# A change to a kernel

A Trainium2 kernel in raw Bass. Each change is traced through the code before it is run; then its result is given, and at the end why.

## The inputs

From the reference program:

~~~python
D_MODEL = 1024
BATCH = 1
SEQ = 512
DEPTH = 2
CHUNK = 64
HEAD_DIM = 64
CONV_WIDTH = 4
ROPE_THETA = 10000.0
EPS = 1e-6
N_BRANCH = 4
LRU_WIDTH = D_MODEL
LRU_BLOCKS = D_MODEL // HEAD_DIM
LRU_BLOCK = LRU_WIDTH // LRU_BLOCKS
LRU_C = 8.0
SSD_WIDTH = D_MODEL
SSD_HEAD_DIM = 64
SSD_HEADS = SSD_WIDTH // SSD_HEAD_DIM
SSD_GROUPS = 2
SSD_STATE = 128
SSD_CONV_CH = SSD_WIDTH + 2 * SSD_GROUPS * SSD_STATE
SWA_HEADS = D_MODEL // HEAD_DIM
SWA_KV_HEADS = 4
SWA_WIDTH = SWA_HEADS * HEAD_DIM
SWA_KV_WIDTH = SWA_KV_HEADS * HEAD_DIM
WINDOW = 128
WINDOW_CHUNKS = WINDOW // CHUNK
DIFF_HEADS = D_MODEL // (2 * HEAD_DIM)
DIFF_WIDTH = DIFF_HEADS * 2 * HEAD_DIM
Q_BLOCK = 128
IN_SIZES = (LRU_WIDTH, LRU_WIDTH,
            SSD_WIDTH, SSD_CONV_CH, SSD_HEADS,
            SWA_WIDTH, SWA_KV_WIDTH, SWA_KV_WIDTH, SWA_WIDTH,
            DIFF_WIDTH, DIFF_WIDTH, DIFF_WIDTH, DIFF_WIDTH,
            N_BRANCH * D_MODEL)
D_IN = sum(IN_SIZES)
~~~

The reference program's inputs, by name, type and shape:

~~~text
x: float32 [1, 512, 1024]
pre_norm_g: float32 [2, 1024]
w_in: float32 [2, 1024, 15376]
b_merge: float32 [2, 4096]
lru_conv_w: float32 [2, 4, 1024]
lru_conv_b: float32 [2, 1024]
lru_w_r: float32 [2, 16, 64, 64]
lru_b_r: float32 [2, 1024]
lru_w_i: float32 [2, 16, 64, 64]
lru_b_i: float32 [2, 1024]
lru_lambda: float32 [2, 1024]
ssd_conv_w: float32 [2, 4, 1536]
ssd_conv_b: float32 [2, 1536]
ssd_dt_bias: float32 [2, 16]
ssd_a_log: float32 [2, 16]
ssd_d: float32 [2, 16]
ssd_norm_g: float32 [2, 1024]
swa_sinks: float32 [2, 16]
diff_lq1: float32 [2, 64]
diff_lk1: float32 [2, 64]
diff_lq2: float32 [2, 64]
diff_lk2: float32 [2, 64]
diff_norm_g: float32 [2, 128]
w_branch: float32 [2, 4, 1024, 1024]
w_out: float32 [2, 1024, 1024]
post_norm_g: float32 [2, 1024]
~~~

## The kernel

This version passes the check below. Parts that the changes do not touch are left out, as marked.

~~~python
import math
from contextlib import ExitStack
import numpy as np
import concourse.bass as bass
from concourse import mybir
F32 = mybir.dt.float32
F16 = mybir.dt.float16
BF16 = mybir.dt.bfloat16
ACT = mybir.ActivationFunctionType
ALU = mybir.AluOpType
AX = mybir.AxisListType.X
P = 128
D = 1024
S = 512
L = 2
KT = D // P
ST = S // P
HD = 64
PW = 256
EPS = 1e-6
WS = 64.0
IWS = 1.0 / WS
NS = 2
NB = 2
# ... lines 25 to 31 left out
PANELS = []
# ... lines 33 to 54 left out
SLOT = {(k, i): p for p, (k, i, _, _) in enumerate(PANELS)}
# ... lines 56 to 64 left out
TURN_OF = {SLOT[("conv", _i)] + (2 if _i == 8 else 1): _i for _i in (8, 0, 2, 4, 6)}
SWA0 = SLOT[("qc", 0)] + 3
DIFF0 = SLOT[("qd", 0)] + 5
DIFF_END = {DIFF0 + 4 * h + 4: h for h in range(4)}
CONV_SLOTS = [p for p in range(NP) if PANELS[p][0] in ("xa", "conv")]
# ... lines 70 to 75 stand in the diff
    "df_or": 32, "df_s": 32, "df_sq": 4, "df_y": 8, "dt_raw": 1, "dta16_ready": 1, "dta_ready": 1, "dve_free": 92,
    "fin_ss": 4, "fin_sum": 4, "first_cols": 2, "first_hi": 2, "first_in": 16, "first_lo": 2, "first_par": 3,
    "first_turned": 1, "gate_ready": 32, "h_hi": 16, "h_lo": 16, "hi_done": 79, "lam_e": 2, "lo_done": 79,
    "load0": 624, "lru_a2": 8, "lru_beta": 4, "lru_bw": 8, "lru_gates": 8, "lru_par": 1, "lru_v": 8, "lru_vv": 8,
    "lru_w": 8, "lru_ww": 8, "lru_y": 8, "m_acc": 24, "m_hi": 8, "m_lo": 8, "out_sq": 8, "pool_chain": 8,
    "post_in": 16, "pre_ss": 4, "rope_dma": 832, "rope_done": 13, "rope_hi": 26, "rope_lo": 26, "rope_sin": 13,
    "rope_stack": 576, "rows_in": 16, "second_in": 16, "sp_exp": 1, "sp_in": 1, "ssd_T": 8, "ssd_exp": 8, "ssd_g": 8,
    "ssd_mt": 8, "ssd_norm": 2, "ssd_out": 8, "ssd_read": 8, "ssd_ss": 2, "ssd_st": 6, "ssd_tri": 16, "ssd_x": 8,
    "ssd_y": 8, "step_in": 16, "sw_T": 16, "sw_Ta": 16, "sw_e": 16, "sw_m": 16, "sw_n": 16, "sw_o": 16, "sw_s": 16,
# ... lines 85 to 92 stand in the diff
    if PANELS[p][0] == "ga":
        return 8, 15
    if p in SSD_END:
        return 8, 9
# ... lines 97 to 107 left out
def dve_frees(tile):
    return sum(freed_by_vector(t) for t in range(tile + 1))
# ... lines 110 to 112 left out
    return sum(PANELS[t // 2][0] in ("ga", "z", "gc", "gd", "mg") for t in range(tile))
# ... lines 114 to 117 left out
    return sum(PANELS[t // 2][0] in ("ga", "z", "gc", "gd") for t in range(tile + 1))
def conv_tiles(p):
    return 2 * sum(q < p for q in CONV_SLOTS)
K_ID, K_TRI, K_ONES, K_COS, K_SIN = 0, 128, 256, 384, 896
K_KEPT = 1408
K_STRICT, K_ML, K_MR, K_N = 1408, 1536, 1664, 1920
A_G, A_BM, A_CW, A_CB, A_BR, A_BI, A_LAM, A_N = 0, 8, 40, 72, 80, 88, 96, 104
B_CW, B_CB, B_NG, B_DG, B_N = 0, 48, 60, 68, 69
R_DTB, R_AL, R_D, R_SINK, R_LQ, R_LI, R_N = 0, 16, 32, 48, 64, 320, 322
def program(nc, x, w_in, w_branch, w_out, w_r, w_i, cols_a, cols_b, rows, post_g, consts, out):
    ctx = ExitStack()
    with ctx:
        def sb(name, shape, dt=F32):
            return ctx.enter_context(nc.sbuf_tensor(name, shape, dt))
        xres = sb("xres", [P, ST, D])
        hT = sb("hT", [P, 2, KT, S], F16)
        M = sb("M", [P, 8, S])
        ys = sb("ys", [P, 2, 4096])
        X = sb("X", [P, 11264])
        Y = sb("Y", [P, 8416])
        stage = sb("stage", [P, NS, KT, PW])
        wsp = sb("wsp", [P, NB, 2, KT, PW], F16)
        G = sb("G", [P, 2, S])
        T = sb("T", [P, 1024])
        K = sb("K", [P, K_KEPT])
        rowp = sb("rowp", [P, R_N])
        colA = sb("colA", [P, A_N])
# ... lines 145 to 148 left out
        small = sb("small", [P, 141])
        taps = sb("taps", [P, 80])
        PS = ctx.enter_context(nc.psum_tensor("PS", [P, 8, 512], F32))
        ident, tri, ones = (K[:, a:a + P] for a in (K_ID, K_TRI, K_ONES))
# ... lines 153 to 189 left out
        dtw = Y[:, 2048:2176].rearrange("p (k n) -> p k n", k=KT)
        dtws = Y[:, 2176:2304].bitcast(F16).rearrange("p (h k n) -> p h k n", h=2, k=KT)
# ... lines 192 to 206 left out
        pg = Y[:, 0:1024]
        Mseq = M[:, :, :].rearrange("p a b -> p (a b)").rearrange("p (s n) -> p s n", s=ST)
        rowsA, rowsB = X[0:A_N, 8192:8192 + P], X[0:B_N, 8192 + P:8192 + 2 * P]
        wo = X[:, 0:8192].bitcast(F16).rearrange("p (h k n) -> p h k n", h=2, k=KT)
        ss, rin = small[:, 0:4], small[:, 88:92]
# ... lines 212 to 219 left out
        eps = small[:, 68:69]
        nlam, ng2 = small[:, 69:70], small[:, 70:71]
        sp4, nsp4 = small[:, 72:80], small[:, 80:88]
        lsum = small[:, 102:104]
        part = small[:, 8:16].rearrange("p (q u) -> p q u", q=ST)
        nss, nrin = small[:, 4:8], small[:, 104:108]
        eps64 = small[:, 108:109]
# ... lines 227 to 233 stand in the diff
                 "pool_chain", "xn_T", "h_hi", "h_lo", "dt_raw", "sp_in", "sp_exp", "dta_ready", "cs_done",
                 "cs_ready", "dec_ready", "lru_par", "conv_first", "lru_gates", "lru_a", "lru_v", "lru_w", "lru_a2",
                 "lru_vv", "lru_ww", "lru_beta", "lru_bw", "lru_y", "y_hi", "y_lo", "conv_tanh", "conv_silu",
                 "xt_done", "xt_read", "rope_dma", "rope_sin", "rope_done", "rope_hi", "rope_lo", "rope_stack",
# ... lines 238 to 242 left out
        s = {n: ctx.enter_context(nc.semaphore(n)) for n in kept + names}
        load = [s["load0"], s["load1"]]
        x_in = [s["x_in0"], s["x_in1"], s["x_in2"], s["x_in3"]]
        early, late = slice(0, 3 * P), slice(3 * P, S)
# ... lines 247 to 250 left out
        def panel_source(p, of_layer):
            kind, i, which, c0 = PANELS[p]
            if which == "in":
                src = w_in[of_layer:of_layer + 1, :, c0:c0 + PW]
            elif which == "br":
                src = w_branch[of_layer * 4 + i // 4:of_layer * 4 + i // 4 + 1, :, c0:c0 + PW]
            else:
                src = w_out[of_layer:of_layer + 1, :, c0:c0 + PW]
            return src.rearrange("a (k p) n -> p (a k) n", p=P)
# ... lines 260 to 262 left out
        def load_step(sp, of_layer):
            sp.dma_start(dtw, w_in[of_layer:of_layer + 1, :, C_DT:C_DT + 16].rearrange("a (k p) n -> p (a k) n", p=P))\
                .then_inc(s["step_in"], 16)
# ... lines 266 to 268 left out
        def load_first(sp, of_layer):
            load_columns(sp, of_layer)
            sp.dma_start(stage[:, 0], panel_source(0, of_layer)).then_inc(s["first_in"], 16)
            load_step(sp, of_layer)
        def load_second(sp, of_layer):
            load_rows(sp, of_layer)
# ... lines 275 to 280 stand in the diff
            pe.transpose(PS[:, 5, 0:B_N], rowsB, ident[0:B_N, 0:B_N]).then_inc(s["first_turned"], 1)
        def start_columns(act, layer):
            act.wait_ge(s["first_turned"], at("first_turned", 1, layer))
            act.activation(colA[:, :], PS[:, 4, 0:A_N], ACT.Copy).then_inc(s["first_cols"], 1)
            act.activation(colB[:, :], PS[:, 5, 0:B_N], ACT.Copy).then_inc(s["first_cols"], 1)
        def start_scalar(act, layer):
            act.wait_ge(s["first_in"], at("first_in", 16, layer))
            act.activation(wsp[:, 0, 0], stage[:, 0], ACT.Copy, scale=WS).then_inc(s["first_hi"], 1)
            act.wait_ge(s["step_in"], at("step_in", 16, layer))
            act.activation(dtws[:, 0], dtw, ACT.Copy, scale=WS).then_inc(s["first_hi"], 1)
        def second_scalar(act, layer):
            act.wait_ge(s["second_in"], at("second_in", 16, layer))
            act.activation(wsp[:, 1, 0], stage[:, 1], ACT.Copy, scale=WS).then_inc(s["hi_done"], 1)
        def low_half(dve, part16, whole):
            return dve.scalar_tensor_tensor(out=part16[:, 1].rearrange("p k n -> p (k n)"), in0=whole.rearrange("p k n -> p (k n)"),
                                            scalar=WS, in1=part16[:, 0].rearrange("p k n -> p (k n)"),
                                            op0=ALU.mult, op1=ALU.subtract)
        def start_vector(dve, layer):
            dve.wait_ge(s["first_hi"], at("first_hi", 1, layer))
            low_half(dve, wsp[:, 0], stage[:, 0]).then_inc(s["first_lo"], 1)
            dve.wait_ge(s["first_hi"], at("first_hi", 2, layer))
            low_half(dve, dtws, dtw).then_inc(s["first_lo"], 1)
        def start_parameters(dve, layer):
            dve.wait_ge(s["first_cols"], at("first_cols", 2, layer))
            dve.tensor_scalar(halfA[:, :], colA[:, :], 0.5, None, ALU.mult).then_inc(s["first_par"], 1)
            dve.tensor_scalar(tapsA, colA[:, A_CW:A_CW + 32], IWS, None, ALU.mult).then_inc(s["first_par"], 1)
            dve.tensor_scalar(tapsB, colB[:, B_CW:B_CW + 48], IWS, None, ALU.mult).then_inc(s["first_par"], 1)
        def second_vector(dve, layer):
            dve.wait_ge(s["hi_done"], at("hi_done", 1, layer))
            low_half(dve, wsp[:, 1], stage[:, 1]).then_inc(s["lo_done"], 1)
        def turned_hi(act, layer, last):
            for k in range(KT):
                act.wait_ge(s["xn_T"], at("xn_T", KT * last + k + 1, layer))
                act.activation(hT[:, 0, k, late if last else early], turned_at(k, last), ACT.Copy, scale=colA[:, A_G + k:A_G + k + 1])\
                    .then_inc(s["h_hi"], 1)
        def turned_lo(dve, layer, last):
            for k in range(KT):
                dve.wait_ge(s["h_hi"], at("h_hi", KT * last + k + 1, layer))
                tokens = late if last else early
                dve.scalar_tensor_tensor(out=hT[:, 1, k, tokens], in0=turned_at(k, last), scalar=colA[:, A_G + k:A_G + k + 1],
                                         in1=hT[:, 0, k, tokens], op0=ALU.mult, op1=ALU.subtract).then_inc(s["h_lo"], 1)
        block_guard = nc.Block()
        block = block_guard.__enter__()
        @block.sync
# ... lines 325 to 336 stand in the diff
            def one_layer(layer, nxt):
                def load_panel(n):
                    if n == NS:
                        sp.wait_ge(s["first_lo"], at("first_lo", 1, layer))
                    if n > NS:
                        sp.wait_ge(s["lo_done"], at("lo_done", n - NS, layer))
                    sp.dma_start(stage[:, n % NS], panel_source(LOADS[n], layer)).then_inc(load[n % NS], 16)
# ... lines 344 to 371 left out
                sp.dma_start(pg, post_g[layer:layer + 1].rearrange("a b n -> (a b) n").to_broadcast([P, D]))\
                    .then_inc(s["post_in"], 16)
# ... lines 374 to 386 left out
        def _(pe):
            pe.wait_ge(s["consts_in"], 16)
            start_tensor(pe, 0)
            def one_layer(layer, nxt):
                def mm(o, a, b, start, stop):
                    return pe.matmul(o, a, b, start=start, stop=stop, skip_group_check=True)
                def wait_bank(tile):
                    if tile < 4 and layer > 0:
                        pe.wait_ge(s["dve_free"], at("dve_free", dve_frees(2 * NP - 4 + tile), layer - 1))
                    if tile >= 4:
                        if freed_by_vector(tile - 4):
                            pe.wait_ge(s["dve_free"], at("dve_free", dve_frees(tile - 4), layer))
# ... lines 399 to 423 left out
                def tile_product(p, u):
                    b = p % NB
                    tile = 2 * p + u
                    hi, lo = operand(p)
                    if u == 0 and p <= OUT0:
                        pe.wait_ge(s["lo_done"], at("lo_done", LOAD_OF[p] if p < OUT0 else NP - 1, layer))
                        pe.wait_ge(s["hi_done"], at("hi_done", LOAD_OF[p] if p < OUT0 else NP - 1, layer))
                    wait_bank(tile)
                    bank = PS[:, tile % 4]
                    if p >= OUT0:
                        q, half = p - OUT0, slice(S * u, S * u + S)
                        for k in range(KT):
                            if nxt and q == ST - 1 and u == 1 and 2 <= k < 6:
                                turn(nxt, 2 * k - 4)
                                turn(nxt, 2 * k - 3)
                            if q == 0 and u == 0:
                                pe.wait_ge(s["m_lo"], at("m_lo", k + 1, layer))
                            a, al = hi[:, k, q * P:q * P + P], lo[:, k, q * P:q * P + P]
                            mm(bank, a, wo[:, 0, k, half], k == 0, False)
                            mm(bank, a, wo[:, 1, k, half], False, False)
                            last = mm(bank, al, wo[:, 0, k, half], False, k == KT - 1)
                    elif PANELS[p][0] in ("z", "vc", "vd"):
                        for h in range(2):
                            q = 2 * u + h
                            o = bank[:, PW * h:PW * h + PW]
                            for k in range(KT):
                                if k % 2 == 0:
                                    beside(p, 8 * u + 4 * h + k // 2)
                                a, al = hi[:, k, q * P:q * P + P], lo[:, k, q * P:q * P + P]
                                mm(o, a, wsp[:, b, 0, k, :], k == 0, False)
                                mm(o, a, wsp[:, b, 1, k, :], False, False)
                                last = mm(o, al, wsp[:, b, 0, k, :], False, k == KT - 1)
                    else:
                        for k in range(KT):
                            beside(p, 8 * u + k)
                            wh, wl = wsp[:, b, 0, k, P * u:P * u + P], wsp[:, b, 1, k, P * u:P * u + P]
                            mm(bank, wh, hi[:, k, :], k == 0, False)
                            mm(bank, wh, lo[:, k, :], False, False)
                            last = mm(bank, wl, hi[:, k, :], False, k == KT - 1)
                    last.then_inc(s["tile_done"], 1)
# ... lines 464 to 540 left out
                def between(p):
                    if p == 0:
                        pe.wait_ge(s["first_lo"], at("first_lo", 2, layer))
                        for q in range(ST):
                            for k in range(KT):
                                o = PS[:, 4, 16 * q:16 * q + 16]
                                mm(o, hT[:, 0, k, q * P:q * P + P], dtws[:, 0, k, :], k == 0, False)
# ... lines 548 to 554 stand in the diff
                        mm(PS[:, 6, 0:64], ones, d, True, True).then_inc(s["cs_done"], 1)
                    if p in SSD_SLOT:
                        q = SSD_SLOT.index(p)
                        g, c = divmod(q, 4)
                        pe.wait_ge(s["ssd_mt"], at("ssd_mt", q + 1, layer))
                        pe.wait_ge(s["ssd_x"], at("ssd_x", q + 1, layer))
                        for j in range(8):
                            mm(PS[:, 4, HD * j:HD * j + HD], est[:, j, :], xdt[:, j, :], True, True)
                        if c > 0:
                            pe.wait_ge(s["ssd_st"], at("ssd_st", 3 * g + c, layer))
                            last = mm(PS[:, 6, :], CT[:, g, c * P:c * P + P], state.rearrange("p j n -> p (j n)"), True, True)
                        if c < 3:
                            last = mm(PS[:, 5, :], Bseq[:, c, g * P:g * P + P], xw.rearrange("p j n -> p (j n)"), True, True)
                        last.then_inc(s["ssd_out"], 1)
                    if DIFF0 <= p < DIFF0 + 16:
                        for e in range(2):
                            n = 2 * (p - DIFF0) + e
                            pe.wait_ge(s["df_a"], at("df_a", n + 1, layer))
                            for b in range(n % 4 + 1):
                                last = pe.transpose(PS[:, 4 + 2 * e, P * b:P * b + P], dA[:, e, P * b:P * b + P], ident)
                            last.then_inc(s["df_T"], 1)
                def local_out(p):
                    if SWA0 < p <= SWA0 + 8:
                        for e in range(2):
# ... lines 579 to 583 left out
                            for c in range(2):
                                keys = (vC if c else vE)[:, i, HD * j:HD * j + HD]
                                for t in range(2):
                                    o = PS[HD * t:HD * t + HD, 5 + 2 * e, 0:PW].rearrange("p (u n) -> p u n", u=2)[:, :, HD * c:HD * c + HD]
                                    last = mm(o, keys, sPT[:, e, 2 * c:2 * c + 2, HD * t:HD * t + HD], True, True)
                            last.then_inc(s["sw_o"], 1)
                def gates(p):
                    if p > 0 and PANELS[p - 1][0] == "ga":
                        for u in range(2):
# ... lines 593 to 598 stand in the diff
                                pe.wait_ge(s["lru_v"], at("lru_v", t - 1, layer))
                            pe.wait_ge(s["dve_free"], at("dve_free", dve_frees(2 * SLOT[("xa", t // 2)] + u), layer))
                            mm(PS[:, 4 + 2 * u, :], wbd[:, t, 0, :], cbuf[:, u, :], True, True)
                            mm(PS[:, 5 + 2 * u, :], wbd[:, t, 1, :], cbuf[:, u, :], True, True).then_inc(s["lru_gates"], 1)
                def middle(p):
                    if p in TURN_OF:
                        i = TURN_OF[p]
                        for u in range(2):
                            n = [8, 0, 2, 4, 6].index(i) * 2 + u
                            pe.wait_ge(s["conv_silu"], at("conv_silu", conv_tiles(SLOT[("conv", i)]) - 8 + 1 + u, layer))
                            if n == 0:
                                pe.wait_ge(s["lru_w"], at("lru_w", 8, layer))
# ... lines 611 to 644 left out
                def turn(of, k):
                    if k == 0:
                        pe.wait_ge(s["xn_ready"], at("xn_ready", 3, of))
                        pe.wait_ge(s["first_cols"], at("first_cols", 2, of))
                    if k >= 4:
                        pe.wait_ge(s["h_lo"], at("h_lo", k - 3, of))
                    for q in range(3):
                        last = pe.transpose(turned_at(k, 0)[:, P * q:P * q + P], Mseq[:, q, k * P:k * P + P], ident)
                    last.then_inc(s["xn_T"], 1)
                def turn_last(k):
                    if k == 0:
# ... lines 656 to 666 stand in the diff
                            turn_last(k + 2)
                        o = PS[:, 2 * p + u, tokens]
                        wh, wl = wsp[:, p, 0, k, P * u:P * u + P], wsp[:, p, 1, k, P * u:P * u + P]
                        mm(o, wh, hT[:, 0, k, tokens], k == 0, False)
                        mm(o, wh, hT[:, 1, k, tokens], False, False)
# ... lines 672 to 692 stand in the diff
                        start_tensor(pe, nxt)
                    before(p)
                    tile_product(p, 0)
                    tile_product(p, 1)
# ... lines 697 to 699 left out
        def _(act):
            def square_x(q):
                act.wait_ge(x_in[q], 16)
                act.activation(ys[:, 0, D * q:D * q + D], xres[:, q, :], ACT.Square, accum_out=nss[:, q:q + 1])\
                    .then_inc(s["first_ss"], 1)
# ... lines 705 to 719 stand in the diff
                    chain[0] += 1
                    ins.then_inc(s["act_chain"], 1)
                    act.wait_ge(s["act_chain"], chain[0])
                def split_hi(n):
# ... lines 724 to 726 left out
                    if NB <= p < OUT0:
                        act.wait_ge(s["tile_done"], at("tile_done", 2 * (p - NB + 1), layer))
                    act.activation(split_part(p, 0), stage[:, n % NS], ACT.Copy, scale=WS).then_inc(s["hi_done"], 1)
                def copy(o, i, scale=1.0):
                    return act.activation(o, i, ACT.Copy, scale=scale)
                def evacuate(p, u):
# ... lines 733 to 735 left out
                    act.wait_ge(s["tile_done"], at("tile_done", tile + 1, layer))
                    if kind in ("ga", "z", "gc", "gd", "mg"):
                        n = gate_writes(tile)
                        if n >= 2:
                            act.wait_ge(s["dve_free"], at("dve_free", dve_frees(gate_user(n - 2)), layer))
                        if kind == "mg":
                            bm = halfA[:, A_BM + 2 * i + u:A_BM + 2 * i + u + 1]
                            act.activation(G[:, u], bank, ACT.Tanh, scale=0.5 * IWS, bias=bm).then_inc(s["act_free"], 1)
                        else:
                            act.activation(G[:, u], bank, ACT.Tanh, scale=0.5 * IWS).then_inc(s["gate_ready"], 1)
# ... lines 746 to 807 left out
                def before(p):
# ... lines 809 to 813 left out
                    if p > 0 and PANELS[p - 1][0] == "ga":
                        j = PANELS[p - 1][1]
                        act.wait_ge(s["lru_par"], at("lru_par", 1, layer))
                        for u in range(2):
# ... lines 818 to 822 left out
                            act.activation(vbuf[:, u, :], rbuf[:, u, :], ACT.Tanh, scale=sp4[:, t:t + 1], bias=sp4[:, t:t + 1])\
                                .then_inc(s["lru_v"], 1)
                            act.activation(rbuf[:, u, :], rbuf[:, u, :], ACT.Exp, scale=nsp8[:, t:t + 1], bias=nsp8[:, t:t + 1])\
                                .then_inc(s["lru_a2"], 1)
                            act.activation(wbuf[:, u, :], PS[:, 5 + 2 * u], ACT.Tanh, scale=0.5, bias=halfA[:, A_BI + t:A_BI + t + 1])\
                                .then_inc(s["lru_w"], 1)
                    if p > 0 and PANELS[p - 1][0] == "conv":
                        for u in range(2):
                            n = conv_tiles(p - 1) + u
                            act.wait_ge(s["dve_free"], at("dve_free", dve_frees(2 * (p - 1) + u), layer))
                            if n - 8 >= 2:
                                act.wait_ge(s["conv_silu"], at("conv_silu", n - 8 - 1, layer))
                            act.activation(rbuf[:, u, :], cbuf[:, u, :], ACT.Tanh, scale=0.5).then_inc(s["conv_tanh"], 1)
                    if SWA0 <= p < SWA0 + 8:
                        for e in range(2):
# ... lines 838 to 842 left out
                            act.activation(sd[:, e], sd[:, e], ACT.Exp).then_inc(s["sw_e"], 1)
                    if p in DIFF_END:
                        mean = dss[:, DIFF_END[p] % 2]
                        act.wait_ge(s["df_or"], at("df_or", 8 * DIFF_END[p] + 8, layer))
                        act.activation(mean, mean, ACT.Sqrt, scale=1.0 / P, bias=eps).then_inc(s["df_sq"], 1)
                def between(p):
                    if p > 0 and PANELS[p - 1][0] == "ga":
                        j = PANELS[p - 1][1]
                        act.wait_ge(s["lru_vv"], at("lru_vv", 2 * j + 2, layer))
                        act.activation(vbuf, vbuf, ACT.Sqrt).then_inc(s["lru_beta"], 1)
                    if p == 0:
# ... lines 854 to 865 stand in the diff
                        link(act.activation(cdec.rearrange("p c j -> p (c j)"), PS[:, 6, 0:64], ACT.Exp))
                        act.activation(dend.rearrange("p c j -> p (c j)"), dend.rearrange("p c j -> p (c j)"), ACT.Exp)\
                            .then_inc(s["dec_ready"], 1)
                    if DIFF0 <= p < DIFF0 + 16:
                        for e in range(2):
                            n = 2 * (p - DIFF0) + e
                            nk = (n % 4 + 1) * P
                            act.wait_ge(s["df_T"], at("df_T", n + 1, layer))
                            if n >= 2:
                                act.wait_ge(s["df_o"], at("df_o", n - 1, layer))
                            copy(dPT[:, e, 0:nk], PS[:, 4 + 2 * e, 0:nk]).then_inc(s["df_Tr"], 1)
                def middle(p):
                    if p - 1 in DIFF_END:
                        h2 = DIFF_END[p - 1]
                        for u in range(2):
                            act.wait_ge(s["df_y"], at("df_y", 2 * h2 + u + 1, layer))
                            if h2 == 0 and u == 0:
                                act.wait_ge(s["tile_done"], at("tile_done", 2 * (SLOT[("br", 7)] + 1), layer))
# ... lines 884 to 931 left out
                                act.wait_ge(s["tile_done"], at("tile_done", 2 * (SLOT[("br", 3)] + 1), layer))
# ... lines 933 to 938 left out
                                act.wait_ge(s["tile_done"], at("tile_done", 2 * (SLOT[("br", 11)] + 1), layer))
                            copy(Y_HI[0][:, 2 * i + u, :], M[:, 2 * i + u, :], 1.0 / P).then_inc(s["m_hi"], 1)
                for p in range(NP):
# ... lines 942 to 954 left out
                    if p >= OUT0:
                        q = p - OUT0
                        act.wait_ge(s["fin_sum"], at("fin_sum", q + 1, layer))
                        act.activation(ss[:, q:q + 1], ss[:, q:q + 1], ACT.Sqrt, scale=1.0 / D, bias=eps64).then_inc(s["fin_ss"], 1)
                        if nxt:
                            act.wait_ge(s["x_new"], at("x_new", q + 1, layer))
                            link(act.activation(ys[:, 1, D * q:D * q + D], xres[:, q, :], ACT.Square, accum_out=nss[:, q:q + 1]))
                            act.activation(nss[:, q:q + 1], nss[:, q:q + 1], ACT.Sqrt, scale=1.0 / D, bias=eps).then_inc(s["pre_ss"], 1)
# ... lines 963 to 972 left out
        def _(dve):
            def scale_x(q):
                dve.wait_ge(s["first_ss"], 2 * q + 2)
                dve.reciprocal(nrin[:, q:q + 1], nss[:, q:q + 1]).then_inc(s["first_rin"], 1)
                dve.wait_ge(s["first_rin"], q + 1)
# ... lines 978 to 991 stand in the diff
            dve.tensor_copy(masks[:, :], Y[:, P:4 * P])
            dve.tensor_copy(tri16, tri).then_inc(s["tables_cast"], 1)
            chain = [0]
            def one_layer(layer, nxt):
# ... lines 996 to 999 left out
                def stt(o, a, c, b, op0, op1):
                    return dve.scalar_tensor_tensor(out=o, in0=a, scalar=c, in1=b, op0=op0, op1=op1)
                def tt(o, a, b, op):
                    return dve.tensor_tensor(o, a, b, op)
                def split_lo(n):
                    p = LOADS[n]
                    dve.wait_ge(s["hi_done"], at("hi_done", n, layer))
                    stt(split_part(p, 1), stage[:, n % NS], WS, split_part(p, 0), ALU.mult, ALU.subtract).then_inc(s["lo_done"], 1)
                def convolve(u, bank, taps, col, step):
# ... lines 1009 to 1011 left out
                    stt(cbuf[:, u, 3:S], bank[:, 0:S - 3], taps[:, col:col + 1], cbuf[:, u, 3:S], ALU.mult, ALU.add).then_inc(s["dve_free"], 1)
                def evacuate(p, u):
# ... lines 1014 to 1016 left out
                    if kind in ("ga", "z", "gc", "gd"):
# ... lines 1018 to 1027 left out
                        stt(dst, g, 1.0, b, ALU.add, ALU.mult).then_inc(s["dve_free"], 1)
# ... lines 1029 to 1034 left out
                        dve.wait_ge(s["dve_free"], at("dve_free", dve_frees(tile), layer))
                    elif kind == "br":
                        dve.wait_ge(s["act_free"], at("act_free", act_frees(tile - 2), layer))
                        dve.wait_ge(s["tile_done"], at("tile_done", tile + 1, layer))
# ... lines 1039 to 1146 left out
                def local_gated(p):
                    if SWA0 < p <= SWA0 + 8:
                        for e in range(2):
# ... lines 1150 to 1152 left out
                            if n % 4 == 0:
                                dve.wait_ge(s["dve_free"], at("dve_free", dve_frees(2 * SLOT[("gc", j)] + 1), layer))
# ... lines 1155 to 1158 left out
                def scans(p):
                    if p in SCAN_SLOT:
                        for u in range(2):
# ... lines 1162 to 1166 left out
                            stt(hbuf[:, u, :], hbuf[:, u, :], 1.0 / 256, gbuf[:, u, :], ALU.mult, ALU.mult).then_inc(s["lru_y"], 1)
                def between(p):
# ... lines 1169 to 1173 left out
                    if p == 0:
                        dve.wait_ge(s["rows_in"], at("rows_in", 16, layer))
                        dve.wait_ge(s["dt_raw"], at("dt_raw", 1, layer))
# ... lines 1177 to 1179 left out
                        link(dve.tensor_scalar(spw[:, 0, 64:72], colA[:, A_LAM:A_LAM + 8], -1.0, None, ALU.mult))
                        sp_ = softplus()
                        link(dve.tensor_copy(dtv.rearrange("p c j -> p (c j)"), sp_[:, 0:64]))
                        stt(dta, dtv, -1.0, ea.unsqueeze(1).to_broadcast([P, ST, 16]), ALU.mult, ALU.mult).then_inc(s["dta_ready"], 1)
# ... lines 1184 to 1189 stand in the diff
                        dve.wait_ge(s["lru_par"], at("lru_par", 1, layer))
                        link(tt(prod, lq[:, :, 0, :], lq[:, :, 1, :], ALU.mult))
                        dve.tensor_reduce(lsum, prod, AX, ALU.add).then_inc(s["lam_e"], 1)
                        dve.wait_ge(s["lam_e"], at("lam_e", 2, layer))
                        link(tt(nlam, lsum[:, 1:2], lsum[:, 0:1], ALU.subtract))
                        link(tt(nlam, nlam, rowp[:, R_LI:R_LI + 1], ALU.subtract))
                        link(stt(ng2, colB[:, B_DG:B_DG + 1], 1.0 / P, rowp[:, R_LI + 1:R_LI + 2], ALU.mult, ALU.mult))
                        for t in range(2):
# ... lines 1198 to 1204 stand in the diff
                            .then_inc(s["cs_ready"], 1)
                        dve.wait_ge(s["cs_ready"], at("cs_ready", 1, layer))
                        link(dve.tensor_copy(dta16[:, 0], dta))
                        tt(dta16[:, 1], dta, dta16[:, 0], ALU.subtract).then_inc(s["dta16_ready"], 1)
                    if p in SSD_SLOT:
# ... lines 1210 to 1222 left out
                        tt(yf, yf, PS[:, 4, :], ALU.add).then_inc(s["ssd_read"], 1)
# ... lines 1224 to 1227 left out
                def middle(p):
# ... lines 1229 to 1235 left out
                    if p in DIFF_END:
                        h2 = DIFF_END[p]
                        for u in range(2):
# ... lines 1239 to 1241 left out
                            stt(dy[:, u, :], PS[:, 4 + 2 * u, :], ng2, gD[h2 % 2][:, u, :], ALU.mult, ALU.mult).then_inc(s["df_y"], 1)
                    if p > 0 and PANELS[p - 1][0] in ROTATED:
                        n = rope_index(p - 1)
                        dve.wait_ge(s["rope_sin"], at("rope_sin", n + 1, layer))
                        tt(rcos, rcos, rswap, ALU.add).then_inc(s["rope_done"], 1)
# ... lines 1247 to 1253 left out
                for p in range(NP):
# ... lines 1255 to 1269 left out
                    evacuate(p, 1)
                    after(p)
                    if p >= OUT0:
# ... lines 1273 to 1294 stand in the diff
                            if q == 1:
                                start_vector(dve, nxt)
                                start_parameters(dve, nxt)
# ... lines 1298 to 1304 left out
        def _(pool):
            def one_layer(layer, nxt):
                def tt(o, a, b, op):
                    return pool.tensor_tensor(o, a, b, op)
                def rope(p):
                    n = rope_index(p)
                    if n == 0:
                        pool.wait_ge(s["tables_in"], 16)
                    pool.wait_ge(s["rope_dma"], at("rope_dma", 64 * (n + 1), layer))
                    tt(rswap, rswap, sinT.unsqueeze(1).to_broadcast([P, 2, S]), ALU.mult).then_inc(s["rope_sin"], 1)
# ... lines 1315 to 1456 left out
~~~

## The check

Each version is built for the chip and then run in the instruction-level simulator with its race detector on. The run must end, and the outputs must be finite and agree with the reference within bounds. A version can fail by a data race, a semaphore race, a deadlock, NaN or inf, wrong values, a read of memory that it has not written, or a refusal by the build. The simulator fills memory that was never written with NaN and refuses most reads of bytes that still belong to an earlier tile.

## Change 1, to the kernel above

~~~diff
--- before.py
+++ after.py
@@ -70,6 +70,8 @@
 GATES_AT = 2
 SCAN_SLOT = {(SLOT[("vc", 0)] if _j == 3 else SLOT[("ga", _j)] + 2): _j for _j in range(4)}
 LOCAL_OUT_AT = 8
+SUMS_IN = SLOT[("ga", 1)]
+MIXES_IN = SLOT[("ga", 2)]
 PER_LAYER = {
     "act_free": 68, "cols_in": 32, "conv_first": 20, "conv_silu": 12, "conv_tanh": 12, "cs_done": 1, "cs_ready": 1,
     "dec_ready": 1, "df_T": 32, "df_Tr": 32, "df_a": 32, "df_e": 32, "df_m": 32, "df_n": 4, "df_nT": 8, "df_o": 32,
@@ -85,8 +87,9 @@
     "sw_vE": 3, "sw_y": 16, "tile_done": 160, "wbd_in": 64, "wbd_zero": 1, "x_new": 4, "xn_T": 16, "xn_ready": 4,
     "xt_done": 10, "xt_read": 10, "y_hi": 32, "y_lo": 32, "yb_hi": 8, "yb_lo": 8,
 }
+ENTERED_BY_PARTS = {"xn_T", "h_hi", "h_lo"}
 def at(name, n, layer):
-    return layer * PER_LAYER[name] + n
+    return (layer - (name in ENTERED_BY_PARTS)) * PER_LAYER[name] + n
 def product_steps(p):
     if DIFF0 <= p < DIFF0 + 16:
         return 12, 15
@@ -227,7 +230,8 @@
         sinkP, nsp8 = small[:, 125:133], small[:, 133:141]
         tapsA, tapsB = taps[:, 0:32], taps[:, 32:80]
         gss, grin = small[:, 92:96], small[:, 96:100]
-        kept = ["consts_in", "masks_in", "x_in0", "x_in1", "x_in2", "x_in3", "first_ss", "first_rin", "eps_set", "tables_in", "tables_cast"]
+        kept = ["consts_in", "masks_in", "x_in0", "x_in1", "x_in2", "x_in3", "first_ss", "first_rin", "eps_set", "tables_in", "tables_cast",
+                "whole_T", "whole_hi", "whole_lo"]
         names = ["cols_in", "first_in", "step_in", "second_in", "rows_in", "first_turned", "first_cols", "first_hi",
                  "first_lo", "first_par", "xn_ready", "stored", "wbd_zero", "wbd_in", "post_in", "load0", "load1",
                  "hi_done", "lo_done", "tile_done", "act_free", "dve_free", "gate_ready", "act_chain", "dve_chain",
@@ -275,6 +279,8 @@
             sp.dma_start(stage[:, 1], panel_source(1, of_layer)).then_inc(s["second_in"], 16)
         def turned_at(k, last):
             return PS[:, 4 + k % 4, P * (k // 4):P * (k // 4) + P] if last else PS[:, 4 + k % 4, early]
+        def whole_at(k):
+            return PS[:, (4, 5, 6, 7, 2, 3, 4, 5)[k]]
         def start_tensor(pe, layer):
             pe.wait_ge(s["cols_in"], at("cols_in", 32, layer))
             pe.transpose(PS[:, 4, 0:A_N], rowsA, ident[0:A_N, 0:A_N])
@@ -325,12 +331,11 @@
         def _(sp):
             sp.dma_start(K[:, 0:K_COS], consts[:, 0:K_COS]).then_inc(s["consts_in"], 16)
             load_columns(sp, 0)
-            for q in range(3):
+            for q in range(ST):
                 sp.dma_start(xres[:, q, :], x[0, q * P:q * P + P, :]).then_inc(x_in[q], 16)
             sp.dma_start(stage[:, 0], panel_source(0, 0)).then_inc(s["first_in"], 16)
-            sp.dma_start(xres[:, 3, :], x[0, 3 * P:S, :]).then_inc(x_in[3], 16)
+            sp.dma_start(stage[:, 1], panel_source(1, 0)).then_inc(s["second_in"], 16)
             load_step(sp, 0)
-            sp.dma_start(stage[:, 1], panel_source(1, 0)).then_inc(s["second_in"], 16)
             load_rows(sp, 0)
             sp.dma_start(Y[:, 0:K_N - K_KEPT], consts[:, K_KEPT:K_N]).then_inc(s["masks_in"], 16)
             sp.dma_start(K[:, K_COS:K_KEPT], consts[:, K_COS:K_KEPT]).then_inc(s["tables_in"], 16)
@@ -548,7 +553,9 @@
                                 mm(o, hT[:, 0, k, q * P:q * P + P], dtws[:, 1, k, :], False, False)
                                 last = mm(o, hT[:, 1, k, q * P:q * P + P], dtws[:, 0, k, :], False, k == KT - 1)
                         last.then_inc(s["dt_raw"], 1)
-                    if p == 1:
+                    if p == SUMS_IN:
+                        pe.wait_ge(s["lru_v"], at("lru_v", 2, layer))
+                        pe.wait_ge(s["lru_w"], at("lru_w", 2, layer))
                         pe.wait_ge(s["dta_ready"], at("dta_ready", 1, layer))
                         d = dta.rearrange("p c j -> p (c j)")
                         mm(PS[:, 5, 0:64], tri, d, True, True)
@@ -593,6 +600,9 @@
                             t = 2 * PANELS[p - 1][1] + u
                             if t == 0:
                                 pe.wait_ge(s["wbd_in"], at("wbd_in", 64, layer))
+                                pe.wait_ge(s["dt_raw"], at("dt_raw", 1, layer))
+                                pe.wait_ge(s["dta_ready"], at("dta_ready", 1, layer))
+                            if t == 2:
                                 pe.wait_ge(s["dec_ready"], at("dec_ready", 1, layer))
                             if t >= 2:
                                 pe.wait_ge(s["lru_w"], at("lru_w", t - 1, layer))
@@ -656,11 +666,42 @@
                         pe.wait_ge(s["xn_ready"], at("xn_ready", 4, layer))
                     pe.wait_ge(s["h_lo"], at("h_lo", KT + k - 3, layer))
                     pe.transpose(turned_at(k, 1), Mseq[:, 3, k * P:k * P + P], ident).then_inc(s["xn_T"], 1)
+                def turn_whole(k):
+                    if k == 0:
+                        pe.wait_ge(s["xn_ready"], at("xn_ready", 4, 0))
+                        pe.wait_ge(s["first_cols"], at("first_cols", 2, 0))
+                    if k >= 6:
+                        pe.wait_ge(s["whole_lo"], k - 5)
+                    for q in range(ST):
+                        last = pe.transpose(whole_at(k)[:, P * q:P * q + P], Mseq[:, q, k * P:k * P + P], ident)
+                    last.then_inc(s["whole_T"], 1)
+                def first_product():
+                    def weight(h, k, u):
+                        return wsp[:, 0, h, k, P * u:P * u + P]
+                    for k in range(6):
+                        turn_whole(k)
+                    pe.wait_ge(s["first_hi"], at("first_hi", 1, 0))
+                    for k in range(6):
+                        pe.wait_ge(s["whole_hi"], k + 1)
+                        for u in range(2):
+                            mm(PS[:, u], weight(0, k, u), hT[:, 0, k, :], k == 0, False)
+                    for k in range(6, KT):
+                        turn_whole(k)
+                    pe.wait_ge(s["first_lo"], at("first_lo", 1, 0))
+                    for k in range(KT):
+                        pe.wait_ge(s["whole_hi"], k + 1)
+                        for u in range(2):
+                            mm(PS[:, u], weight(1, k, u), hT[:, 0, k, :], False, False)
+                            if k >= 6:
+                                mm(PS[:, u], weight(0, k, u), hT[:, 0, k, :], False, False)
+                    for u in range(2):
+                        for k in range(KT):
+                            pe.wait_ge(s["whole_lo"], k + 1)
+                            last = mm(PS[:, u], weight(0, k, u), hT[:, 1, k, :], False, k == KT - 1)
+                        last.then_inc(s["tile_done"], 1)
                 def part_product(p, u, tokens):
                     wait_bank(2 * p + u)
                     for k in range(KT):
-                        if layer == 0 and p == 0 and u == 0 and tokens is early and k < 4:
-                            turn(layer, k + 4)
                         if p == 0 and u == 0:
                             pe.wait_ge(s["h_lo"], at("h_lo", KT * (tokens is late) + k + 1, layer))
                         if p == 1 and tokens is early and 2 <= k < 6:
@@ -672,21 +713,23 @@
                         last = mm(o, wl, hT[:, 0, k, tokens], False, k == KT - 1)
                     return last
                 if layer == 0:
+                    first_product()
+                    between(0)
+                    tile_product(1, 0)
+                else:
+                    pe.wait_ge(s["first_hi"], at("first_hi", 1, layer))
+                    pe.wait_ge(s["first_lo"], at("first_lo", 1, layer))
+                    part_product(0, 0, early)
+                    part_product(0, 1, early)
                     for k in range(4):
-                        turn(layer, k)
-                pe.wait_ge(s["first_hi"], at("first_hi", 1, layer))
-                pe.wait_ge(s["first_lo"], at("first_lo", 1, layer))
-                part_product(0, 0, early)
-                part_product(0, 1, early)
-                for k in range(4):
-                    turn_last(k)
-                pe.wait_ge(s["hi_done"], at("hi_done", 1, layer))
-                pe.wait_ge(s["lo_done"], at("lo_done", 1, layer))
-                part_product(1, 0, early)
-                part_product(0, 0, late).then_inc(s["tile_done"], 1)
-                part_product(0, 1, late).then_inc(s["tile_done"], 1)
-                between(0)
-                part_product(1, 0, late).then_inc(s["tile_done"], 1)
+                        turn_last(k)
+                    pe.wait_ge(s["hi_done"], at("hi_done", 1, layer))
+                    pe.wait_ge(s["lo_done"], at("lo_done", 1, layer))
+                    part_product(1, 0, early)
+                    part_product(0, 0, late).then_inc(s["tile_done"], 1)
+                    part_product(0, 1, late).then_inc(s["tile_done"], 1)
+                    between(0)
+                    part_product(1, 0, late).then_inc(s["tile_done"], 1)
                 tile_product(1, 1)
                 for p in range(2, NP):
                     if nxt and p == OUT0 + 1:
@@ -705,15 +748,20 @@
                 act.wait_ge(s["first_ss"], 2 * q + 1)
                 act.activation(nss[:, q:q + 1], nss[:, q:q + 1], ACT.Sqrt, scale=1.0 / D, bias=eps).then_inc(s["first_ss"], 1)
             act.wait_ge(s["eps_set"], 1)
+            act.activation(small[:, 100:101], eps, ACT.Sqrt)
             square_x(0)
             square_x(1)
             start_columns(act, 0)
             square_x(2)
-            start_scalar(act, 0)
-            turned_hi(act, 0, 0)
             square_x(3)
+            act.wait_ge(s["first_in"], at("first_in", 16, 0))
+            act.activation(wsp[:, 0, 0], stage[:, 0], ACT.Copy, scale=WS).then_inc(s["first_hi"], 1)
+            for k in range(KT):
+                act.wait_ge(s["whole_T"], k + 1)
+                act.activation(hT[:, 0, k, :], whole_at(k), ACT.Copy, scale=colA[:, A_G + k:A_G + k + 1]).then_inc(s["whole_hi"], 1)
+            act.wait_ge(s["step_in"], at("step_in", 16, 0))
+            act.activation(dtws[:, 0], dtw, ACT.Copy, scale=WS).then_inc(s["first_hi"], 1)
             second_scalar(act, 0)
-            turned_hi(act, 0, 1)
             chain = [0]
             def one_layer(layer, nxt):
                 def link(ins):
@@ -854,12 +902,13 @@
                         act.wait_ge(s["sp_in"], at("sp_in", 1, layer))
                         link(act.activation(ea, rowp[:, R_AL:R_AL + 16], ACT.Exp))
                         act.activation(spw[:, 2, :], spw[:, 1, :], ACT.Exp).then_inc(s["sp_exp"], 1)
-                        act.wait_ge(s["lam_e"], at("lam_e", 1, layer))
-                        act.activation(lsum, lsum, ACT.Exp).then_inc(s["lam_e"], 1)
                     if p in SSD_SLOT and SSD_SLOT.index(p) % 4 > 0:
                         g, c = divmod(SSD_SLOT.index(p), 4)
                         square(g, c - 1)
-                    if p == 1:
+                    if p == MIXES_IN:
+                        act.wait_ge(s["lam_e"], at("lam_e", 1, layer))
+                        act.activation(lsum, lsum, ACT.Exp).then_inc(s["lam_e"], 1)
+                    if p == SUMS_IN:
                         act.wait_ge(s["cs_done"], at("cs_done", 1, layer))
                         act.wait_ge(s["cs_ready"], at("cs_ready", 1, layer))
                         act.activation(ecs.rearrange("p c j -> p (c j)"), PS[:, 5, 0:64], ACT.Exp)
@@ -978,14 +1027,18 @@
                 dve.tensor_scalar(Mseq[:, q, :], xres[:, q, :], nrin[:, q:q + 1], None, ALU.mult).then_inc(s["xn_ready"], 1)
             dve.memset(eps64, WS * WS * EPS)
             dve.memset(eps, EPS).then_inc(s["eps_set"], 1)
-            for q in range(3):
+            for q in range(ST):
                 scale_x(q)
-            start_vector(dve, 0)
-            turned_lo(dve, 0, 0)
-            scale_x(3)
             start_parameters(dve, 0)
+            dve.wait_ge(s["first_hi"], at("first_hi", 1, 0))
+            low_half(dve, wsp[:, 0], stage[:, 0]).then_inc(s["first_lo"], 1)
+            for k in range(KT):
+                dve.wait_ge(s["whole_hi"], k + 1)
+                dve.scalar_tensor_tensor(out=hT[:, 1, k, :], in0=whole_at(k), scalar=colA[:, A_G + k:A_G + k + 1],
+                                         in1=hT[:, 0, k, :], op0=ALU.mult, op1=ALU.subtract).then_inc(s["whole_lo"], 1)
+            dve.wait_ge(s["first_hi"], at("first_hi", 2, 0))
+            low_half(dve, dtws, dtw).then_inc(s["first_lo"], 1)
             second_vector(dve, 0)
-            turned_lo(dve, 0, 1)
             dve.wait_ge(s["masks_in"], 16)
             dve.wait_ge(s["consts_in"], 16)
             dve.tensor_copy(strict16, Y[:, 0:P])
@@ -1184,6 +1237,7 @@
                         link(dve.tensor_scalar(sp4, sp_[:, 64:72], 4.0, None, ALU.mult))
                         link(dve.tensor_scalar(nsp8, sp_[:, 64:72], -8.0, None, ALU.mult))
                         dve.tensor_scalar(nsp4, sp_[:, 64:72], -4.0, None, ALU.mult).then_inc(s["lru_par"], 1)
+                    if p == MIXES_IN:
                         prod = spw[:, 8:10, :].rearrange("p i n -> p (i n)")[:, 0:128].rearrange("p (i n) -> p i n", i=2)
                         lq = rowp[:, R_LQ:R_LQ + 256].rearrange("p (i t n) -> p i t n", i=2, t=2)
                         dve.wait_ge(s["dta_ready"], at("dta_ready", 1, layer))
@@ -1198,7 +1252,7 @@
                             own = slice(HD * t, HD * t + HD)
                             sinks = rowp[:, R_SINK:R_SINK + 16].rearrange("p (h t) -> p h t", t=2)
                             link(dve.tensor_copy(sinkP[own], sinks[own, :, t]))
-                    if p == 1:
+                    if p == SUMS_IN:
                         dve.wait_ge(s["cs_done"], at("cs_done", 1, layer))
                         link(dve.tensor_copy(cs.rearrange("p c j -> p (c j)"), PS[:, 5, 0:64]))
                         tt(dend.rearrange("p c j -> p (c j)"), PS[:, 6, 0:64], cs.rearrange("p c j -> p (c j)"), ALU.subtract)\
@@ -1273,22 +1327,24 @@
                         q = p - OUT0
                         if nxt and q == 3:
                             turned_lo(dve, nxt, 0)
+                        if q == 0:
+                            dve.wait_ge(s["post_in"], at("post_in", 16, layer))
+                        for u in range(2):
+                            half_q = slice(S * u, S * u + S)
+                            dve.wait_ge(s["tile_done"], at("tile_done", 2 * p + u + 1, layer))
+                            tt(Mseq[:, q, half_q], PS[:, (2 * p + u) % 4], pg[:, half_q], ALU.mult).then_inc(s["dve_free"], 1)
+                        dve.wait_ge(s["dve_free"], at("dve_free", dve_frees(2 * p + 1), layer))
                         dve.wait_ge(s["out_sq"], at("out_sq", 2 * q + 2, layer))
                         tt(ss[:, q:q + 1], part[:, q, 0:1], part[:, q, 1:2], ALU.add).then_inc(s["fin_sum"], 1)
-                        if q == 0:
-                            dve.wait_ge(s["post_in"], at("post_in", 16, layer))
                         dve.wait_ge(s["fin_ss"], at("fin_ss", q + 1, layer))
                         link(dve.reciprocal(rin[:, q:q + 1], ss[:, q:q + 1]))
-                        for u in range(2):
-                            half_q = slice(S * u, S * u + S)
-                            stt(Mseq[:, q, half_q], PS[:, (2 * p + u) % 4], rin[:, q:q + 1], pg[:, half_q], ALU.mult, ALU.mult)\
-                                .then_inc(s["dve_free"], 1)
-                            if not nxt:
-                                dve.wait_ge(s["dve_free"], at("dve_free", dve_frees(2 * p + u), layer))
-                                tt(xres[:, q, half_q], xres[:, q, half_q], Mseq[:, q, half_q], ALU.add).then_inc(s["x_new"], 1)
+                        if not nxt:
+                            for u in range(2):
+                                half_q = slice(S * u, S * u + S)
+                                stt(xres[:, q, half_q], Mseq[:, q, half_q], rin[:, q:q + 1], xres[:, q, half_q], ALU.mult, ALU.add)\
+                                    .then_inc(s["x_new"], 1)
                         if nxt:
-                            dve.wait_ge(s["dve_free"], at("dve_free", dve_frees(2 * p + 1), layer))
-                            tt(xres[:, q, :], xres[:, q, :], Mseq[:, q, :], ALU.add).then_inc(s["x_new"], 1)
+                            stt(xres[:, q, :], Mseq[:, q, :], rin[:, q:q + 1], xres[:, q, :], ALU.mult, ALU.add).then_inc(s["x_new"], 1)
                             dve.wait_ge(s["pre_ss"], at("pre_ss", q + 1, layer))
                             link(dve.reciprocal(nrin[:, q:q + 1], nss[:, q:q + 1]))
                             dve.tensor_scalar(Mseq[:, q, :], xres[:, q, :], nrin[:, q:q + 1], None, ALU.mult).then_inc(s["xn_ready"], 1)
~~~

### Trace

1. Hunks in order.
 - Constants `SUMS_IN` and `MIXES_IN` name the ga1 and ga2 slots.
 - `at` subtracts one layer for `xn_T`, `h_hi`, `h_lo`.
 - New semaphores: `whole_T`, `whole_hi`, `whole_lo`.
 - `whole_at` uses banks 4,5,6,7,2,3,4,5.
 - Sync reorders the opening DMAs.
 - PE moves the sums in PS5/PS6 from p==1 to `SUMS_IN` and splits the gate waits.
 - PE gets `turn_whole` and `first_product` for layer 0.
 - ACT adds a Sqrt into `small[:, 100:101]`, the whole turns, and later lambda and sums.
 - DVE opens with whole rows and moves lambda and sums.
 - The DVE output stage multiplies PSUM by `pg` into `Mseq` before the `out_sq` wait, then applies `rin` from SBUF.

2. `at`: layer 1 now gives 0 + n. Layer 0 no longer increments these three semaphores for its own turns in the printed code, since `turned_hi(act, 0, ...)`, `turned_lo(dve, 0, ...)` and PE's `turn(layer, ...)` calls are gone and `turn_last` now runs only in the `else` branch. `turn(nxt, ...)` and `part_product` run with layer 1, so their counts start at 1. Balanced. Any layer-0 use in the left-out lines cannot be tested.

3. Opening, banks. `start_tensor` writes PS4 and PS5, and ACT reads them in `start_columns`. Could `turn_whole(0)` overwrite them early? It waits `first_cols` 2, so no. Trips: k=0..3 use banks 4..7, k=4 bank 2, k=5 bank 3. k=6 reuses bank 4 after `whole_lo` 1, and k=7 reuses bank 5 after `whole_lo` 2. ACT reads bank k before DVE does, ordered by `whole_hi` k+1. `tile_product(1, 0)` writes bank 2 (tile 2) after `first_product` has waited `whole_lo` 8, which covers k=4. `tile_product(1, 1)` uses bank 3 likewise.

4. Opening, sums. Banks 0 and 1 each start at k=0 of the first loop. hi×hi covers 0..5, then 6..7 in the second loop; the low weight covers 0..7; the low activation covers 0..7 with stop at k=7. All 24 terms appear per tile. The two tiles lie in different banks, so one start flag does not disturb the other. `whole_hi` 8 and `whole_lo` 8 have each been waited for before `between(0)` reads all of hT.

5. Opening, cycle? PE needs `first_hi` 1 after six turns. ACT does four squares, the columns, then `first_hi`. DVE does `scale_x` 0..3 and the parameters, then `first_lo`, then the whole rows. Turn 6 needs `whole_lo` 1, which needs `whole_hi` 1 and `first_hi` 1, both already possible. `between(0)` needs `first_lo` 2: ACT emits `first_hi` 2 after `whole_hi` 8, and DVE follows. `second_scalar` and `second_vector` follow, supplying tile 2. No cycle.

6. Opening, other operands. The added Sqrt reads `eps` after `eps_set`. Its output column 100 lies between `grin` (96:100) and `lsum` (102:104); no printed name owns it. `stage[:, 1]` is loaded into unused space. `beside(1, k)` now runs for u=0 in layer 0; its body is left out.

7. dt and gates. dt products are in PS4 and DVE reads them for `dta_ready`. Gates t=0 write PS4 and PS5; do they overtake that read? The new `dta_ready` wait at t==0 closes it. At `SUMS_IN`, PS5 and PS6 held gates of t=0 and t=1. PS5 is read by the tanh that raises `lru_w`. The reader of PS6 is in left-out lines; if it precedes `lru_v` on ACT, the `lru_v` 2 wait covers it. The next gates (t=2) wait `dec_ready`, after both ACT reads and, through `cs_ready`, the DVE reads. ACT also waits `cs_ready` before reading PS5, so those bank reads do not overlap.

8. Lambda at `MIXES_IN`. DVE raises `lam_e` 1, ACT raises 2, DVE waits 2. Both run in `between` of the same slot. `prod` uses `spw`, whose placement is left out. `nlam` and `ng2` are used in the printed `DIFF_END` code. No printed conflict.

9. Output arithmetic. New: `Mseq = PS*pg`, then `xres = Mseq*rin + xres`, equal to the old result. `dve_frees(2 * p + 1)` is waited before `Mseq` is read. The `Mseq` overwrite follows PE's `m_lo` 8 through `tile_done`. `rin` goes through `link`. Values stand.

10. Output banks. Formerly DVE waited `out_sq` 2q+2 before reading `PS[:, (2 * p + u) % 4]`. Who raises `out_sq`? Its line is left out. It feeds `part[:, q, u]`, the sum of squares of the unscaled product (hence `eps64 = WS * WS * EPS`). The Trainium skill's PSUM page says GPSIMD cannot read PSUM, so it is ACT or DVE. The old DVE output block had no printed `tile_done` wait and reached the bank through `out_sq`; the new block needs one. That fits ACT squaring the bank after `tile_done`.

11. On that reading, ACT and DVE now both start on bank (2p+u)%4 from the same `tile_done` value, with nothing printed between them. The PSUM page counts ScalarE and VectorE reads of one bank × quadrant at one time as a collision, reads against reads included. Both span 128 partitions. The first such pair is q=0, u=0.

12. Reuse. `wait_bank` for q=2, u=0 waits `dve_frees` of q=0, u=0, since output tiles raise `dve_free`. That increment formerly followed `out_sq` 2; now it precedes it on DVE. So the wait no longer implies that the square of q=0, u=0 has finished reading its bank, and PE writes it with start=True. Could another wait order them? PE's printed output waits are `m_lo`, `lo_done` and `hi_done` at OUT0, and turns only at q=3. `fin_sum` and `fin_ss` connect ACT and DVE, not PE. In layer 1, where `nxt` is false, even the turns are absent. The rest of `wait_bank` is left out; the printed branch does not supply the order.

13. Weighing. The opening, the gate moves and the arithmetic hold. The removed `out_sq` ordering is the weak place. It leaves a simultaneous two-engine bank access at q=0 and an unordered PE write over an ACT read at q=2. The collision is met first, in layer 0. Both rest on the square being an ACT read of the bank, which the printed lines suggest but do not show. Forecast: the race detector reports a PSUM conflict in the output stage.

Verdict before the run: it fails with a data race (chance of passing: 38 in 100).

### Result

The version failed with a data race.

~~~text
PsumBankConflict: PSUM bank conflict (core 0): Activation READ(PS) and the earlier DVE READ(PS) both use PSUM bank 0, partitions 0-31, and nothing orders them: the earlier instruction is DVE instruction #717 and engine Activation is only synchronized with DVE instructions through #716.
Prior Instruction I-17444 : DVE TensorTensor wait:S[tile_done]>=153 out=[dt.float32@M_set:[[4096, 128], [1, 512]]] in=[dt.float32@PS_set:[[4096, 128], [1, 512]], dt.float32@Y_set:[[8416, 128], [1, 512]]] op=AluOpType.mult  update:S[dve_free]++1
Current Instruction I-14250 : ACT Activation wait:S[tile_done]>=153 out=[dt.float32@Y_set+3072:[[8416, 128], [1, 512]], dt.float32@small_set+8:[[141, 128], [1, 1]]] in=[dt.float32@PS_set:[[4096, 128], [1, 512]], 0, 1, 0] func=ActivationFunctionType.Square  update:S[out_sq]++1
~~~

## Trying a fix

Step 11 found this pair. Count 153 is `2 * p + u + 1` for tile 152, output row q=0, u=0, on bank 0: the DVE multiply and the ACT Square wait for it alike. Counting `out_sq` before each multiply also closes step 12.

~~~diff
--- before.py
+++ after.py
@@ -1332,5 +1332,5 @@
                         for u in range(2):
                             half_q = slice(S * u, S * u + S)
-                            dve.wait_ge(s["tile_done"], at("tile_done", 2 * p + u + 1, layer))
+                            dve.wait_ge(s["out_sq"], at("out_sq", 2 * q + u + 1, layer))
                             tt(Mseq[:, q, half_q], PS[:, (2 * p + u) % 4], pg[:, half_q], ALU.mult).then_inc(s["dve_free"], 1)
                         dve.wait_ge(s["dve_free"], at("dve_free", dve_frees(2 * p + 1), layer))
~~~

Each multiply now follows the Square of its own bank, and the Square follows `tile_done`, so `dve_free` again covers both readers before PE reuses the bank. The wait asks for no more than the former `out_sq` wait did, so a cycle is unlikely. ACT's next increment follows the counted ones. What remains is a fault in layer 1, or in left-out lines, that the stop in layer 0 hid. Chance of passing: 86 in 100.

The patched version passed the check.

The run confirms that the order removed in the output stage was the fault that stopped this version. The patched version was not run on a chip. The patch cures it: DVE reads each bank only after that bank's Square has finished. It gives up only the overlap of the two reads of one bank; the later `out_sq` 2q+2 wait is now implied. That the Square of u=1 raises the count 2q+2 rests on left-out lines; the message shows only the Square of q=0, u=0. No hunk was tested alone.

## Why change 1 failed

Two reads count: the PSUM page of the Trainium skill has ScalarE and VectorE reads of one bank and quadrant collide, and the detector reports such a pair when nothing orders it. Before the change, the `out_sq` 2q+2 wait kept the DVE reads behind both squares. On a chip harm comes when the reads overlap: an error status and mostly wrong data for the colliding readers.

The trace in hindsight. The forecast was right. Steps 10 and 11 decided it, from the removed order and the PSUM page's reads-against-reads rule.

Step 12 has one false listing: "PE's printed output waits are `m_lo`, `lo_done` and `hi_done` at OUT0, and turns only at q=3". `start_tensor(pe, nxt)` at `p == OUT0 + 1` also waits `cols_in`.

Step 8 also misstates a use: of `nlam` and `ng2`, the printed `DIFF_END` code reads only `ng2`; no printed line there reads `nlam`.

Steps 10 to 13 guessed the left-out Square; the message confirms an ACT read of the bank. Step 12's later PE overwrite was not reached in the failing run. In the patched version `dve_free` follows `out_sq` again, so that fault is gone. Steps 6, 7 and 8 left doubts on unseen lines that this failure does not settle; the patched version keeps those hunks and passed.

To carry over. When a PSUM access is moved ahead of a semaphore wait, check whether that wait was what kept it off another engine's access to the same bank and quadrant, since ScalarE and VectorE reads of one bank and quadrant collide too.
